# A change to a kernel

A Trainium2 kernel in raw Bass. Each change is traced through the code before it is run; then its result is given, and at the end why.

## The inputs

From the reference program:

~~~python
D_MODEL = 1024
BATCH = 1
SEQ = 256
DEPTH = 2
N_HEADS = 16
HEAD_DIM = D_MODEL // N_HEADS
N_A_LAYERS = DEPTH // 2
N_B_LAYERS = DEPTH - N_A_LAYERS
Q_BLOCK = 128
DILATED_GROUPS = ((128, 1), (512, 4), (2048, 16))
N_GROUPS = len(DILATED_GROUPS)
NUM_BUCKETS = 32
MAX_DISTANCE = 2048
D_FF = -(-8 * D_MODEL // (3 * 256)) * 256
RMS_EPS = 1e-6
NEG_INF = -1e30
kernel_name = "yoco_stickbreak_dilated_hybrid"
_drawn_inputs = setup_inputs
def setup_inputs(seed: int = 0) -> dict:
    key = jax.random.key(seed)
    ks = jax.random.split(key, 12)
    f32 = jnp.float32
    d = D_MODEL
    x = jax.random.normal(ks[0], (BATCH, SEQ, d), f32)
    norm_gains = 1.0 + 0.1 * jax.random.normal(ks[1], (DEPTH, 4, d), f32)
    w_qkv_a = jax.random.normal(ks[2], (N_A_LAYERS, d, 3 * d), f32) * d ** -0.5
    w_o_a = jax.random.normal(ks[3], (N_A_LAYERS, d, d), f32) * d ** -0.5
    g_kv = 1.0 + 0.1 * jax.random.normal(ks[4], (d,), f32)
    w_kv_b = jax.random.normal(ks[5], (d, N_GROUPS * 2 * d), f32) * d ** -0.5
    w_q_b = jax.random.normal(ks[6], (N_B_LAYERS, d, N_GROUPS * d), f32) * d ** -0.5
    w_o_b = jax.random.normal(ks[7], (N_B_LAYERS, d, d), f32) * d ** -0.5
    rel_bias = 0.5 * jax.random.normal(ks[8], (NUM_BUCKETS, N_HEADS), f32)
    w_gate_up = jax.random.normal(ks[9], (DEPTH, d, 2 * D_FF), f32) * d ** -0.5
    w_down = jax.random.normal(ks[10], (DEPTH, D_FF, d), f32) * D_FF ** -0.5
    return {"x": x, "norm_gains": norm_gains, "w_qkv_a": w_qkv_a, "w_o_a": w_o_a,
            "g_kv": g_kv, "w_kv_b": w_kv_b, "w_q_b": w_q_b, "w_o_b": w_o_b,
            "rel_bias": rel_bias, "w_gate_up": w_gate_up, "w_down": w_down}
def setup_inputs(seed=0):
    import zlib
    import numpy as np
    out = dict(_drawn_inputs(seed))
    spreads = {}
    factors = {}
    for name, (base, spread) in spreads.items():
        noise = np.random.default_rng([zlib.crc32(name.encode()), seed]).standard_normal(out[name].shape)
        drawn = base * np.exp(spread * noise) if base else spread * noise
        out[name] = __import__('jax').numpy.asarray(drawn.astype(out[name].dtype))
    for name, factor in factors.items():
        out[name] = (out[name] * factor).astype(out[name].dtype)
    return out
~~~

## The kernel

This version passes the check below. Parts that the changes do not touch are left out, as marked.

~~~python
import math
import numpy as np
import concourse.bass as bass
from concourse import mybir
from contextlib import ExitStack
D = 1024
SEQ = 256
P = 128
NT = SEQ // P
KT = D // P
NH = 16
DH = D // NH
PAIRS = NH // 2
# ... lines 14 to 16 left out
GROUPS = ((128, 1), (512, 4), (2048, 16))
NG = len(GROUPS)
R = GROUPS[1][1]
RUN = SEQ // R
# ... lines 21 to 23 left out
SCALE = DH ** -0.5
OUTSIDE = -1e30
LOWEST = -3e38
HALF = D // 2
UNIT = 2048
# ... lines 29 to 35 stand in the diff
B0 = FA0 + 3 * STEPS
WOB0 = B0 + 6 * PAIRS
FB0 = WOB0 + 4
UNITS = FB0 + 3 * STEPS
def shape_constants():
    i = np.arange(P)
    eye = np.eye(P, dtype=np.float32)
# ... lines 43 to 58 stand in the diff
    large = exact + (np.log(np.maximum(n, 1).astype(np.float32) / exact)
                     / math.log(MAX_DISTANCE / exact) * (BUCKETS - exact)).astype(np.int32)
    bucket = np.where(n < exact, n, np.minimum(large, BUCKETS - 1))
    select = (bucket[None, :] == np.arange(BUCKETS)[:, None]).astype(np.float32)
    return {"square": square, "mask": mask, "select": select}
def build(nc, x, norm_gains, w_qkv_a, w_o_a, g_kv, w_kv_b, w_q_b, w_o_b, rel_bias, w_gate_up, w_down,
# ... lines 65 to 67 left out
    ds = bass.ds
    x_dram = x[0].rearrange("(t p) d -> t p d", p=P)
    qkv_dram = w_qkv_a[0].rearrange("(k p) (c n) -> p c k n", p=P, c=3)
    q_dram = w_q_b[0].rearrange("(k p) (g n) -> p k g n", p=P, g=NG)
    kv_dram = w_kv_b.rearrange("(k p) (g c n) -> p c k g n", p=P, g=NG, c=2)
# ... lines 73 to 76 left out
    bias_rows = nc.dram_tensor("bias_rows", [NH, 2 * R - 1, 2 * RUN], F32, kind="Internal").ap()
    with ExitStack() as ctx:
        def sb(name, shape, dt=F32):
            return ctx.enter_context(nc.sbuf_tensor(name, shape, dt))
# ... lines 81 to 87 stand in the diff
        xt = sb("xt", [P, 2, KT, SEQ], F32R)
        xkv = sb("xkv", [P, 2, KT, SEQ], F32R)
        ot = sb("ot", [P, 2, KT, SEQ], F32R)
        xn = sb("xn", [P, NT, D])
# ... lines 92 to 98 stand in the diff
        expo = sb("expo", [P, 1])
        work = sb("work", [P, WORK])
        end = [0]
        def carve(n, at=None):
            end[0] = (end[0] if at is None else at) + n
            assert end[0] <= WORK
            return work[:, end[0] - n:end[0]]
# ... lines 106 to 112 stand in the diff
        ka = carve(SEQ)
        va = carve(NT * 2 * P).rearrange("p (t n) -> p t n", t=NT)
        later = carve(P)
        strict = carve(P)
        at = end[0]
        ell, spl, arg, wts = (carve(2 * WA).rearrange("p (h n) -> p h n", h=2) for _ in range(4))
# ... lines 119 to 121 left out
        squares_a = carve(D, at)
        xf = carve(KT * SEQ).rearrange("p (k s) -> p k s", k=KT)
        first_w = [raw[:, 1 + c, 0:KT * P].rearrange("p (k n) -> p k n", k=KT) for c in range(2)]
        post = carve(D, 0)
        delta = carve(D)
        squares = carve(D)
        silu = carve(NT * FC).rearrange("p (t n) -> p t n", t=NT)
# ... lines 129 to 141 stand in the diff
            return lambda n, t: stat[:, first + NT * n + t:first + NT * n + t + 1]
        x_sq, x_rs, h_sq0, h_sq1, h_rs = (column(8 * c) for c in range(5))
        h_sq = (h_sq0, h_sq1)
        peak, npeak, total, inv = (stat[:, 40 + 4 * c:44 + 4 * c] for c in range(4))
        ps = ctx.enter_context(nc.psum_tensor("ps", [P, 8 * 512], F32))
        def bank(b, lo=0, n=512):
            return ps[:, 512 * b + lo:512 * b + lo + n]
        def two_heads(b, n):
            return bank(b, 0, 2 * n).rearrange("p (h n) -> p h n", h=2)
        def banks(b, m, n):
            return ps[:, 512 * b:512 * (b + m)].rearrange("p (m n) -> p m n", m=m)[:, :, 0:n]
# ... lines 153 to 157 left out
        x_again = sem("x_again")
        x_in = [sem(f"x_in{t}") for t in range(NT)]
        eye_in, ones_in, later_in, strict_in, gain_in_s, bias_in, mask_in_s = (sem(n) for n in (
            "eye_in", "ones_in", "later_in", "strict_in", "gain_in", "bias_in", "mask_in"))
        post_in, band_in, bias_stored, out_stored = (sem(n) for n in (
            "post_in", "band_in", "bias_stored", "out_stored"))
# ... lines 164 to 166 left out
        x_made, delta_made, xsq_made, hsq_made, xrs_made, hrs_made, mean_made = (sem(n) for n in (
            "x_made", "delta_made", "xsq_made", "hsq_made", "xrs_made", "hrs_made", "mean_made"))
# ... lines 169 to 178 left out
        job_done, qkb_made, vb_made, q1_done = (sem(n) for n in ("job_done", "qkb_made", "vb_made", "q1_done"))
        block_done, low_made, low_used = (sem(n) for n in ("block_done", "low_made", "low_used"))
        bias_made, s_done, sum_made, peak_made, prob_made, inv_made, norm_made, pt_done, pt_made, pvb_done = (
            sem(n) for n in ("bias_made", "s_done", "sum_made", "peak_made", "prob_made", "inv_made", "norm_made",
# ... lines 183 to 190 left out
        def size(s):
            return KT * P if s < WOA0 else 4 * NG * P if B0 <= s < WOB0 else UNIT
        def parts(s):
            if B0 <= s < WOB0:
                return NG
            first = FA0 if s < B0 else FB0
            n = s - first
            is_down = n >= 2 and (n - 2) % 3 == 2 or n == 3 * STEPS - 1
            return 1 if n < 0 or is_down else 2
        def arrived(s):
# ... lines 201 to 213 stand in the diff
            if n == 2:
                return 8 + 4 * t + k // 2 + 1
            return (4 if n == 1 else 16) + 2 * t + k // 4 + 1
        @block.sync
        def _(sp):
            def load(s, j, shape, src):
                dst = raw[:, s % RAW, 0:size(s)]
                if s >= RAW:
                    sp.wait_ge(lo_made, j * 6 + (s - RAW + 1))
                elif s >= 1:
                    sp.wait_ge(first_used, s)
                d, n = shape(dst), parts(s)
                for c in range(n):
                    sp.dma_start(d[:, :, c, :] if n > 1 else d, src[:, :, c, :] if n > 1 else src
                                 ).then_inc(landed[s % RAW], 16)
            def query_key_a(p, j, cs=range(2)):
                for c in cs:
                    load(query_a(p) + c, j, lambda r: r.rearrange("p (k n) -> p k n", k=KT),
                         qkv_dram[:, c, :, ds(j * (2 * P) + p * P, P)])
            def half_values_a(h, j):
                k4, cols = slice(4 * (h % 2), 4 * (h % 2) + 4), ds(j * (2 * P) + h // 2 * (2 * P), 2 * P)
                load(value_a(h), j, lambda r: r.rearrange("p (k n) -> p k n", k=4), qkv_dram[:, 2, k4, cols])
# ... lines 236 to 238 left out
            def pair_b(p, j):
                for n, c in enumerate((2, 1, 0) if p == 0 else (0, 1, 2)):
                    for half in range(2):
                        k4, cols = slice(4 * half, 4 * half + 4), ds(j * P + p * P, P)
                        load(B0 + 6 * p + 2 * n + half, j,
                             lambda r: r.rearrange("p (k g n) -> p k g n", k=4, g=NG),
                             q_dram[:, k4, :, cols] if c == 0 else kv_dram[:, c - 1, k4, :, cols])
# ... lines 246 to 249 left out
            def two_rows(s, j, src):
                load(s, j, lambda r: r.rearrange("p (k n) -> p k n", k=2), src)
            def swiglu(l, s0):
                gate_up(l, s0, 0, 0)
                with sp.Fori(0, (STEPS - 1) // 2) as j:
                    for i in (1, 2):
                        gate_up(l, s0 + 3 * i - 1, i, j)
                        two_rows(s0 + 3 * i + 1, j, down_dram[l][:, ds(j * 4 + 2 * (i - 1), 2), :])
                two_rows(s0 + 3 * STEPS - 1, 0, down_dram[l][:, 2 * STEPS - 2:2 * STEPS, :])
            sp.dma_start(eye[:, :], square[:, 0, :]).then_inc(eye_in, 16)
            for t in range(NT):
                sp.dma_start(xn[:, t, :], x_dram[t]).then_inc(x_in[t], 16)
            sp.dma_start(first_w[0][:, 0:4], qkv_dram[:, 0, 0:4, 0:P]).then_inc(first_in[0], 16)
            sp.dma_start(first_w[0][:, 4:8], qkv_dram[:, 0, 4:8, 0:P]).then_inc(first_in[1], 16)
            sp.dma_start(first_w[1], qkv_dram[:, 1, :, 0:P]).then_inc(first_in[2], 16)
            half_values_a(0, 0)
            sp.dma_start(ones[:, :], square[:, 3, :]).then_inc(ones_in, 16)
            sp.dma_start(select_in[0:BUCKETS, :], select).then_inc(bias_in, 16)
            sp.dma_start(rel_in[0:BUCKETS, :], rel_bias).then_inc(bias_in, 16)
            sp.dma_start(later, square[:, 1, :]).then_inc(later_in, 16)
            sp.dma_start(strict, square[:, 2, :]).then_inc(strict_in, 16)
            half_values_a(1, 0)
            sp.dma_start(mask_in, mask).then_inc(mask_in_s, 16)
            step_a(1, 0)
            step_a(2, 0)
            with sp.Fori(0, 2) as j:
# ... lines 276 to 278 left out
            for u in range(4):
                two_rows(WOA0 + u, 0, wo_dram[0][:, 2 * u:2 * u + 2, :])
# ... lines 281 to 287 stand in the diff
                pair_b(1, j)
            for u in range(4):
                two_rows(WOB0 + u, 0, wo_dram[1][:, 2 * u:2 * u + 2, :])
            swiglu(1, FB0)
# ... lines 292 to 301 stand in the diff
            def root(dst, src, made, more=0.0):
                pool.tensor_scalar(dst, src, more, EPS, ALU.add, ALU.add).then_inc(mean_made, 1)
# ... lines 304 to 310 left out
            def stats(b):
                for t in range(NT):
                    root_h(b, t)
                for t in range(NT):
                    pool.wait_ge(xsq_made, NT * (b + 1) + t + 1)
                    root(x_rs(b + 1, t), x_sq(b + 1, t), xrs_made)
            def load_post(row):
                pool.dma_start(post, row.broadcast_to([P, D])).then_inc(post_in, 16)
            def head_bias(b, h):
                static = isinstance(h, int)
# ... lines 321 to 341 stand in the diff
                pool.wait_ge(xsq_made, t + 1)
                root(x_rs(0, t), x_sq(0, t), xrs_made)
            pool.wait_ge(eye_in, 16)
            pool.wait_ge(xrs_made, NT)
            for t in range(NT):
                inst = pool.tensor_scalar(ob[:, t, :], eye[:, :], x_rs(0, t), None, ALU.mult)
            inst.then_inc(diag_made, 1)
            pool.wait_ge(bias_out_made, 1)
            found = bias_out[0:NH, :].rearrange("p (r n) -> p r n", r=R)
            pool.dma_start(bias_rows[:, R - 1:2 * R - 1, 0:2 * RUN - 1], found[:, :, 1:2 * RUN]).then_inc(bias_stored, 16)
            pool.dma_start(bias_rows[:, 0:R - 1, 0:2 * RUN - 1], found[:, 1:R, 0:2 * RUN - 1]).then_inc(bias_stored, 16)
# ... lines 353 to 373 left out
        def _(act):
            def hi(s, j=0):
                act.wait_ge(landed[s % RAW], j * (16 * (parts(s) + parts(s + RAW))) + arrived(s))
# ... lines 377 to 380 left out
            def square_h(b, t, last, halves=range(2)):
                for half in halves:
# ... lines 383 to 389 left out
                    cols = slice(HALF * half, HALF * half + HALF)
                    act.activation(squares[:, cols], ps[:, D * t + HALF * half:D * t + HALF * half + HALF], ACT.Square,
                                   scale=D ** -0.5, accum_out=h_sq[half](b, t)).then_inc(hsq_made, 1)
# ... lines 393 to 397 left out
            def cut_x(n, t, first_bank, dst, gain, ks=range(KT)):
                for k in ks:
                    if k % 4 == 0:
                        act.wait_ge(xt_done, x_turned(n, t, k))
                    act.activation(dst[:, 0, k, P * t:P * t + P], bank(first_bank + k // 4, P * (k % 4), P), ACT.Copy,
                                   scale=gains[:, KT * gain + k:KT * gain + k + 1]).then_inc(xt_hi, 1)
            def cut_xkv(t, ks=range(KT)):
                for k in ks:
                    if k % 2 == 0:
                        act.wait_ge(xt_done, x_turned(2, t, k))
                    act.activation(xkv[:, 0, k, P * t:P * t + P], x_block(k, t), ACT.Copy,
                                   scale=gains[:, KT * 8 + k:KT * 8 + k + 1]).then_inc(xt_hi, 1)
# ... lines 410 to 426 left out
            def attend_a(a, j, between, ahead=None):
# ... lines 428 to 432 left out
                act.activation(ell, ell, ACT.Exp, scale=-1.0).then_inc(exp_made, 1)
                act.wait_ge(exp_made, j * 2 + a + 1)
                act.activation(ell, ell, ACT.Ln, bias=1.0).then_inc(ell_made, 1)
                if ahead is not None:
                    ahead()
                if a % 2 == 0:
                    act.wait_ge(w_used, j * 6 + value_a(a + 1) + 1)
                    act.wait_ge(*((pva_done, j * 2 + a) if a else (xrs_made, NT)))
                    for t in range(NT):
                        inst = act.activation(va[:, t, :], bank(2, 2 * P * t, 2 * P), ACT.Copy, scale=x_rs(0, t))
                    inst.then_inc(va_made, 1)
                act.wait_ge(spl_masked, j * 2 + a + 1)
                act.activation(spl_cut[0], spl, ACT.Copy).then_inc(spl_hi, 1)
                between[0]()
                act.wait_ge(stay_made, j * 2 + a + 1)
                act.activation(wts, arg, ACT.Exp).then_inc(wts_made, 1)
                between[1]()
# ... lines 450 to 462 stand in the diff
                    act.wait_ge(w_used, j * 12 + B0 + 6 * p + 2 * (n // 3) + 2)
                else:
# ... lines 465 to 467 left out
                act.activation(low, bank(BLOCK_BANK[n], SEQ, SEQ), ACT.Copy).then_inc(low_made, 1)
            def value_b(p, j, t):
# ... lines 470 to 472 left out
                        act.wait_ge(pvb_done, j * 2 + p - 1)
                else:
# ... lines 475 to 486 stand in the diff
                late = p == 1 and isinstance(j, int)
                hi(s + 4, jj)
# ... lines 489 to 508 left out
            def silu_of(l, s, i, j, t):
# ... lines 510 to 515 left out
                act.activation(silu[:, t, :], bank(4 + t, 0, FC), ACT.Silu, scale=x_rs(2 * l + 1, t)
# ... lines 517 to 545 left out
            act.activation(gains[:, :], bank(3, 0, 9 * KT), ACT.Copy).then_inc(gain_made, 1)
# ... lines 547 to 549 left out
            for half in range(2):
# ... lines 551 to 553 left out
                act.activation(xt[:, 0, ks, :], xf[:, ks, :], ACT.Copy).then_inc(xt_hi, 4 * NT)
            for u in range(2, 6):
                hi(A0 + u)
                if u == 3:
# ... lines 558 to 560 left out
                    act.activation(ones_r, ones[:, :], ACT.Copy).then_inc(exact_made, 1)
# ... lines 562 to 605 left out
            swiglu(1, FB0, [UNITS - 1])
            silu_of(1, UNITS - 4, STEPS - 1, 0, 1)
            for t in range(NT):
# ... lines 609 to 615 stand in the diff
                dve.wait_ge(hi_made, j * 6 + s + 1)
                n, c = size(s), s % CUT
                dve.tensor_tensor(w_lo[:, c, 0:n], raw[:, s % RAW, 0:n], w_hi[:, c, 0:n].bitcast(F32), ALU.subtract
# ... lines 619 to 642 left out
            def scale_h(b, t, halves=range(2)):
                dve.wait_ge(post_in, 16 * (b + 1))
                for half in halves:
                    n, cols = 2 * (NT * b + t) + half + 1, slice(HALF * half, HALF * half + HALF)
# ... lines 647 to 649 left out
                    dve.tensor_tensor(delta[:, cols], bank(2 * t + half), post[:, cols], ALU.mult
                                      ).then_inc(delta_made, 1)
            def update(b, t, halves=range(2)):
                for half in halves:
                    n, cols = 2 * (NT * b + t) + half + 1, slice(HALF * half, HALF * half + HALF)
                    if b == 0 and t == 0 and half == 0:
                        dve.wait_ge(x_again, 16 * R)
# ... lines 657 to 659 left out
                    dve.scalar_tensor_tensor(xn[:, t, cols], delta[:, cols], h_rs(b, t), xn[:, t, cols],
                                             ALU.mult, ALU.add).then_inc(x_made, 1)
# ... lines 662 to 672 left out
            def make_diagonal(n):
                dve.wait_ge(xrs_made, NT * n + NT)
                for t in range(NT):
                    inst = dve.tensor_scalar(ob[:, t, :], eye[:, :], x_rs(n, t), None, ALU.mult)
                inst.then_inc(diag_made, 1)
            def take_rows(use):
                dve.wait_ge(rows_done, use)
# ... lines 680 to 692 stand in the diff
            def scores_a(a, j):
                z = banks(3, 2, WA)
                dve.wait_ge(ell_made, j * 2 + a + 1)
                dve.scalar_tensor_tensor(spl, z, 0.0, ell, ALU.max, ALU.add).then_inc(spl_made, 1)
# ... lines 697 to 701 left out
            def stay_a(a, j):
                dve.wait_ge(arg_made, j * 2 + a + 1)
                dve.wait_ge(r_done, j * 2 + a + 1)
                for lo_, n, b in ((0, SEQ, 5), (SEQ, P, 6)):
                    part = arg[:, :, lo_:lo_ + n]
                    inst = dve.tensor_tensor(part, part, two_heads(b, n), ALU.subtract)
# ... lines 708 to 726 left out
            rows2 = rows[:, :].rearrange("p (g n) -> p g n", g=1).broadcast_to([P, 2, SEQ])
            def two(b):
                return bank(b).rearrange("p (g n) -> p g n", g=2)
            def take_first_pair():
                dve.wait_ge(job_done, 2)
                dve.tensor_tensor(kb[:, 0:2, :], two(0), rows2, ALU.mult).then_inc(qkb_made, 1)
                lo(B0 + 6)
                dve.wait_ge(job_done, 3)
                dve.tensor_tensor(kb[:, 2, :], bank(1, 0, SEQ), rows[:, :], ALU.mult)
                dve.scalar_tensor_tensor(qb[:, 0, :], bank(1, SEQ, SEQ), SCALE, rows[:, :], ALU.mult, ALU.mult
# ... lines 737 to 739 left out
                dve.scalar_tensor_tensor(qb[:, 1, :], bank(0, 0, SEQ), SCALE, rows[:, :], ALU.mult, ALU.mult)
                dve.wait_ge(w_used, B0 + 6)
                dve.scalar_tensor_tensor(qb[:, 2, :], bank(1, 0, SEQ), SCALE, rows[:, :], ALU.mult, ALU.mult
                                         ).then_inc(qkb_made, 1)
            def take_block(p, j, n):
# ... lines 745 to 747 left out
                dve.tensor_tensor(whole, bank(BLOCK_BANK[n], 0, SEQ), low, ALU.add).then_inc(low_used, 1)
                dve.wait_ge(low_used, count)
                if n < NG:
                    inst = dve.scalar_tensor_tensor(qb[:, n, :], whole, SCALE, rows[:, :], ALU.mult, ALU.mult)
                else:
                    inst = dve.tensor_tensor(kb[:, n - NG, :], whole, rows[:, :], ALU.mult)
                inst.then_inc(qkb_made, 1)
# ... lines 755 to 761 stand in the diff
                dve.wait_ge(bias_made, h + 2)
                dve.wait_ge(s_done, h + 1)
# ... lines 764 to 766 left out
                dve.wait_ge(s_done, h + 2)
# ... lines 768 to 770 left out
                for hh in range(2):
                    cols = slice(2 * hh, 2 * hh + 2)
                    dve.wait_ge(sum_made, h + hh + 1)
                    dve.tensor_scalar(npeak[:, cols], peak[:, cols], -1.0, None, ALU.mult).then_inc(peak_made, 1)
            def normalize(a, j, hh):
                h = j * 4 + 2 * a + hh
                cols = slice(2 * hh, 2 * hh + 2)
                dve.wait_ge(prob_made, h + 1)
# ... lines 779 to 790 stand in the diff
                    outputs_b(p - 2, j)
                peaks(p - 1, j)
# ... lines 793 to 808 left out
            def gated(l, i, j, t):
# ... lines 810 to 813 left out
                dve.scalar_tensor_tensor(hid[:, t, :], bank(4 + t, FC, FC), x_rs(2 * l + 1, t), silu[:, t, :],
                                         ALU.mult, ALU.mult).then_inc(hid_made, 1)
            def cut_hidden(l, i, j):
                n, k = l * STEPS + i, hidden_at(i)
                src = two(6)
                dve.wait_ge(ht_done, j * 2 + n + 1)
                dve.tensor_copy(ot[:, 0, k, :], src).then_inc(ht_hi, 1)
# ... lines 821 to 851 left out
            def square_first(t):
# ... lines 853 to 855 left out
                dve.tensor_tensor_reduce(out=squares_a, in0=xn[:, t, :], in1=xn[:, t, :], scale=1.0 / D, scalar=0.0,
                                         op0=ALU.mult, op1=ALU.add, accum_out=x_sq(0, t)).then_inc(xsq_made, 1)
# ... lines 858 to 872 left out
            dve.tensor_copy(bias_out[0:NH, :], ps[0:NH, 3 * 512:4 * 512]).then_inc(bias_out_made, 1)
# ... lines 874 to 901 left out
            dve.tensor_copy(mask_b[:, :], mask_in).then_inc(mask_made, 1)
# ... lines 903 to 946 left out
        def _(pe):
            mm = nc.tensor.matmul
# ... lines 949 to 960 left out
            def transpose_x(n, t, first_bank, halves=range(2)):
                for half in halves:
                    pe.wait_ge(x_made, 2 * (NT * (n - 1) + t) + half + 1)
                    for k in range(4 * half, 4 * half + 4):
                        to = x_block(k, t) if n == 2 else bank(first_bank + half, P * (k % 4), P)
# ... lines 966 to 1002 left out
            def values_a(h, j, ks=range(4)):
# ... lines 1004 to 1010 left out
                for k in ks:
                    for t in range(NT):
                        out, xs = bank(2, 2 * P * t, 2 * P), [xt[:, n, 4 * half + k, P * t:P * t + P] for n in range(2)]
                        mm(out, xs[0], w[0][:, k, :], start=not half and k == 0 and t == 0, stop=False,
                           skip_group_check=True)
# ... lines 1016 to 1030 left out
            def outputs_a(a, j):
# ... lines 1032 to 1035 left out
                for hh in range(2):
                    out = ps[DH * hh:DH * hh + DH, 7 * 512:7 * 512 + SEQ]
                    v = P * (a % 2) + DH * hh
                    mm(out, va[:, 0, v:v + DH], wts[:, hh, 0:SEQ], start=True, stop=False,
                       skip_group_check=True)
# ... lines 1041 to 1139 left out
            def columns_b(p, jj, c, g, b, col):
                x_ = xt if c == 0 else xkv
                for k in range(KT):
# ... lines 1143 to 1150 left out
                    if g == NG - 1 and k % 4 == 3:
                        inst.then_inc(w_used, 1)
                return inst
            def wide_b(p, jj, c, g, b):
                x_, first = xt if c == 0 else xkv, B0 + 6 * p + 2 * c
                w = [cut_unit(first + half, k=4, g=NG) for half in range(2)]
                both = bank(b).rearrange("p (n s) -> p n s", n=2)
                for k in range(KT):
                    if k % 4 == 0:
                        pe.wait_ge(lo_made, jj * 6 + first + k // 4 + 1)
                    mm(both, w[k // 4][0][:, k % 4, g, :], x_[:, :, k, :], start=k == 0, stop=False, skip_group_check=True)
                for k in range(KT):
                    inst = mm(bank(b, 0, SEQ), w[k // 4][1][:, k % 4, g, :], x_[:, 0, k, :], start=False, stop=k == KT - 1,
                              skip_group_check=True)
                    if g == NG - 1 and k % 4 == 3:
                        inst.then_inc(w_used, 1)
                return inst
            def values_b(p, jj, t, ks=range(KT)):
                for k in ks:
# ... lines 1170 to 1175 left out
                    inst = by_x(bank(t, 0, NG * P),
                                [xkv[:, n, k, P * t:P * t + P] for n in range(2)], [v[:, k % 4, :] for v in w], k == 0, k == KT - 1)
                    if t == 1 and k % 4 == 3:
                        inst.then_inc(w_used, 1)
                if t == 0 and k == KT - 1:
# ... lines 1181 to 1229 stand in the diff
                if p >= 2:
                    outputs_b(a - 1, j)
                scores_b(a, j)
                pe.wait_ge(vb_made, j * 4 + 2 * p - 1)
                wide_b(p, jj, 0, 0, 0).then_inc(block_done, 1)
                pe.wait_ge(vb_made, j * 4 + 2 * p)
# ... lines 1236 to 1247 left out
            def keep_busy(n):
                for _ in range(n):
                    mm(bank(2, 0, SEQ), rows[:, 0:P], rows[:, :], start=True, stop=True)
# ... lines 1251 to 1254 left out
            pe.transpose(bank(3, 0, 9 * KT), gain_in[0:9 * KT, :], eye[0:9 * KT, 0:9 * KT]).then_inc(gain_done, 1)
            for t in range(NT):
                pe.wait_ge(x_in[t], 16)
                for k in range(KT):
                    inst = pe.transpose(bank(4 + k // 2, SEQ * (k % 2) + P * t, P), xn[:, t, P * k:P * k + P], eye[:, :])
# ... lines 1260 to 1311 left out
            pe.wait_ge(vb_made, 1)
# ... lines 1313 to 1315 left out
            pe.wait_ge(vb_made, 2)
# ... lines 1317 to 1328 left out
            pe.wait_ge(vb_made, 2 * PAIRS)
# ... lines 1330 to 1343 left out
def kernel(**inputs):
# ... lines 1345 to 1348 left out
    for name, a in [(n, inputs[n]) for n in NAMES] + list(shape_constants().items()):
        a = np.ascontiguousarray(a)
        arrays[f"in_{name}"] = a
        args.append(nc.dram_tensor(f"in_{name}", a.shape, mybir.dt.from_np(a.dtype), kind="ExternalInput").ap())
    args.append(nc.dram_tensor("out_x", (1, SEQ, D), mybir.dt.float32, kind="ExternalOutput").ap())
    build(nc, *args)
    return run_bass_kernel_spmd(nc, [arrays], core_ids=[0]).results[0]["out_x"]
~~~

## The check

Each version is built for the chip and then run in the instruction-level simulator with its race detector on. The run must end, and the outputs must be finite and agree with the reference within bounds. A version can fail by a data race, a semaphore race, a deadlock, NaN or inf, wrong values, a read of memory that it has not written, or a refusal by the build. The simulator fills memory that was never written with NaN and refuses most reads of bytes that still belong to an earlier tile.

## Change 1, to the kernel above

~~~diff
--- before.py
+++ after.py
@@ -29,7 +29,10 @@
 RAW = 3
 CUT = 6
 WORK = 6848
-WB = SEQ + (NG - 1) * RUN
+HR = P // R
+OWN = [(NG - 1) * HR * (t + 1) for t in range(NT)]
+WB = [P * (t + 1) + OWN[t] for t in range(NT)]
+WS = sum(WB)
 A0 = -2
 WOA0 = A0 + 3 * PAIRS
 FA0 = WOA0 + 4
@@ -43,16 +46,18 @@
     later = (i[:, None] > i[None, :]).astype(np.float32)
     strict = (i[:, None] < i[None, :]).astype(np.float32)
     square = np.stack([eye, later, strict, np.ones((P, P), np.float32)], 1)
-    token = R * (np.arange(SEQ) % RUN) + np.arange(SEQ) // RUN
-    own = RUN * (i[:, None] // RUN) + np.arange(RUN)[None, :]
-    every = np.broadcast_to(np.arange(SEQ)[None, :], (P, SEQ))
+    place = np.arange(SEQ)
+    token = P * (place // P) + R * (place % HR) + place % P // HR
+    own = HR * (i[:, None] // HR) + np.arange(HR)[None, :]
     parts = []
-    for t, g, keys in ((0, 0, every), (0, 1, own), (0, 2, own), (1, 0, every)):
-        window, dilation = GROUPS[g]
-        dist = token[P * t:P * t + P, None] - token[keys]
-        seen = (dist >= 0) & (dist % dilation == 0) & (dist // dilation <= window // dilation)
-        parts.append(np.where(seen, 0.0, OUTSIDE))
-    parts.append(np.zeros((P, NG * 2 * P - SEQ - WB)))
+    for t in range(NT):
+        blocks = [(0, np.broadcast_to(place[None, :P * (t + 1)], (P, P * (t + 1))))]
+        blocks += [(g, P * u + own) for u in range(t + 1) for g in range(1, NG)]
+        for g, keys in blocks:
+            window, dilation = GROUPS[g]
+            dist = token[P * t:P * t + P, None] - token[keys]
+            seen = (dist >= 0) & (dist % dilation == 0) & (dist // dilation <= window // dilation)
+            parts.append(np.where(seen, 0.0, OUTSIDE))
     mask = np.concatenate(parts, 1).astype(np.float32)
     n = np.maximum((R * (np.arange(2 * RUN)[None, :] - RUN) + np.arange(R)[:, None]).reshape(-1), 0)
     exact = BUCKETS // 2
@@ -81,7 +86,9 @@
         def sem(name):
             return ctx.enter_context(nc.semaphore(name))
         bands = [bass.AP(bias_rows.tensor, bias_rows.offset + 2 * RUN * r,
-                         [[(2 * R - 1) * 2 * RUN, NH], [1, RUN], [2 * RUN, R], [1, RUN]]) for r in range(R)]
+                         [[(2 * R - 1) * 2 * RUN, NH], [1, HR], [HR, NT], [2 * RUN, R], [1, RUN]]) for r in range(R)]
+        own_bands = bass.AP(bias_rows.tensor, bias_rows.offset + 2 * RUN * (R - 1),
+                            [[(2 * R - 1) * 2 * RUN, NH], [1, HR], [HR, NT], [1, RUN]])
         raw = sb("raw", [P, RAW, UNIT])
         w_hi = sb("w_hi", [P, CUT, UNIT], F32R)
         w_lo = sb("w_lo", [P, CUT, UNIT], F32R)
@@ -92,7 +99,7 @@
         eye = sb("eye", [P, P])
         ones = sb("ones", [P, P])
         gains = sb("gains", [P, 9 * KT])
-        mask_b = sb("mask_b", [P, NG * 2 * P], BF16)
+        mask_b = sb("mask_b", [P, WS], BF16)
         rows = sb("rows", [P, SEQ])
         ob = sb("ob", [P, NT, P])
         stat = sb("stat", [P, 56])
@@ -106,7 +113,7 @@
         gain_in = carve(P, 0)
         select_in = carve(R * 2 * RUN)
         rel_in = carve(NH)
-        mask_in = carve(NG * 2 * P)
+        mask_in = carve(WS)
         bias_out = carve(R * 2 * RUN)
         WA = 3 * P
         qa = carve(SEQ)
@@ -129,13 +136,15 @@
         hid = carve(NT * FC).rearrange("p (t n) -> p t n", t=NT)
         qb = carve(NG * SEQ, 0).rearrange("p (g n) -> p g n", g=NG)
         kb = carve(NG * SEQ).rearrange("p (g n) -> p g n", g=NG)
-        vb = [carve(NT * NG * P).rearrange("p (t n) -> p t n", t=NT) for _ in range(2)]
-        prob = [carve(NT * WB) for _ in range(2)]
+        vb = [carve(NT * P).rearrange("p (t n) -> p t n", t=NT) for _ in range(2)]
+        vown = [carve(R * P).rearrange("p (r n) -> p r n", r=R) for _ in range(2)]
+        TURNED = (0, SEQ, 2 * SEQ, SEQ + P)
+        TW = 2 * SEQ + P
+        prob = [carve(TW) for _ in range(2)]
         turned = prob
-        both_bias = carve(SEQ + WB + 2 * WB)
-        bias = [both_bias[:, (SEQ + WB) * b:(SEQ + WB) * b + 2 * WB] for b in range(2)]
+        bias = [carve(WS) for _ in range(2)]
         band = carve(NT * SEQ).rearrange("p (t s) -> p t s", t=NT)
-        own_band = carve(RUN).rearrange("p (o n) -> p o n", o=1)
+        own_band = carve(NT * RUN).rearrange("p (t n) -> p t n", t=NT)
         whole = carve(SEQ)
         low = ob[:, :, :].rearrange("p t n -> p (t n)")
         def column(first):
@@ -201,13 +210,13 @@
             return 16 * sum(parts(u) for u in range(s % RAW, s + 1, RAW))
         def store(queue, t, half, r):
             cols = slice(HALF * half, HALF * half + HALF)
-            queue.dma_start(by_residue(out[0])[2 * t + r][:, cols], xn[RUN * r:RUN * r + RUN, t, cols]
+            queue.dma_start(by_residue(out[0])[r, t][:, cols], xn[HR * r:HR * r + HR, t, cols]
                             ).then_inc(out_stored, 16)
         BLOCK_BANK = (0, 1, 2, 3, 2, 3)
         def hidden_at(i):
             return slice(2, 4) if i == STEPS - 1 else slice(0, 2)
         def by_residue(v):
-            return v.rearrange("(m r) d -> r m d", r=R)
+            return v.rearrange("(t m r) d -> r t m d", t=NT, r=R)
         def x_block(k, t, tiles=1):
             return bank(4 + k // 2, SEQ * (k % 2) + P * t, P * tiles)
         def x_turned(n, t, k):
@@ -281,7 +290,8 @@
             sp.wait_ge(xt_done, 4)
             sp.wait_ge(xsq_made, NT)
             for r in range(R):
-                sp.dma_start(xn[RUN * (r % 2):RUN * (r % 2) + RUN, r // 2, :], by_residue(x[0])[r]).then_inc(x_again, 16)
+                sp.dma_start(xn[HR * r:HR * r + HR, :, :], by_residue(x[0])[r].rearrange("t m d -> m t d")
+                             ).then_inc(x_again, 16)
             swiglu(0, FA0)
             pair_b(0, 0)
             with sp.Fori(0, PAIRS - 1) as j:
@@ -292,10 +302,9 @@
             for t in range(NT):
                 for half in range(2):
                     sp.wait_ge(x_made, 6 * NT + 2 * t + half + 1)
-                    store(sp, t, half, 0)
-                    if t == 0:
-                        store(sp, t, half, 1)
-            sp.wait_ge(out_stored, 64 * NT)
+                    for r in range(R - 2 * t):
+                        store(sp, t, half, r)
+            sp.wait_ge(out_stored, 16 * 2 * R * NT)
         @block.gpsimd
         def _(pool):
             means = [0]
@@ -321,21 +330,28 @@
                 if not static or h >= 1:
                     pool.wait_ge(bias_made, h)
                 for r in range(R):
-                    pool.dma_start(band[RUN * (r % 2):RUN * (r % 2) + RUN, r // 2, :].rearrange("p (c n) -> p c n", c=R),
-                                   bands[r][ds(h, 1)].rearrange("h m c n -> (h m) c n")).then_inc(band_in, 16)
-                for r in range(2):
-                    pool.dma_start(own_band[RUN * r:RUN * r + RUN, 0, :],
-                                   bands[r][ds(h, 1)][:, :, R - 1 - r, :].rearrange("h m n -> (h m) n")
+                    at_ = slice(HR * r, HR * r + HR)
+                    for t in range(NT):
+                        pool.dma_start(band[at_, t].rearrange("p (c n) -> p c n", c=R),
+                                       bands[r][ds(h, 1)][:, :, t].rearrange("h m c n -> (h m) c n")).then_inc(band_in, 16)
+                    pool.dma_start(own_band[at_], own_bands[ds(h, 1)].rearrange("h m t n -> (h m) t n")
                                    ).then_inc(band_in, 16)
-                pool.wait_ge(band_in, (h * 16 + 16) * (R + 2))
+                pool.wait_ge(band_in, (h * 16 + 16) * (R * (NT + 1)))
                 if not static or h >= 2:
                     pool.wait_ge(sum_made, h - 1)
-                turned_band = band[:, :, ::-1]
-                ends = [v.rearrange("p (a n) -> p a n", n=WB)[:, :, 0:SEQ] for v in (bias[b], mask_b[:, :])]
-                own = [v[:, SEQ:WB].rearrange("p (g n) -> p g n", g=2) for v in (bias[b], mask_b[:, :])]
-                pool.tensor_tensor(ends[0], ends[1], turned_band, ALU.add)
-                pool.tensor_tensor(own[0], own[1], own_band[:, 0:1, ::-1].broadcast_to([P, 2, RUN]), ALU.add
-                                   ).then_inc(bias_made, 1)
+                def part(v, t):
+                    first = WB[0] * t
+                    every = v[:, first:first + P * (t + 1)].rearrange("p (u c n) -> p u c n", u=t + 1, c=R)
+                    own = v[:, first + P * (t + 1):first + WB[t]].rearrange("p (u g n) -> p u g n", u=t + 1, g=NG - 1)
+                    return every, own
+                for t in range(NT):
+                    to, blocked = part(bias[b], t), part(mask_b, t)
+                    distances = band[:, t, ::-1].rearrange("p (c u n) -> p u c n", c=R, u=NT)
+                    pool.tensor_tensor(to[0], blocked[0], distances[:, 0:t + 1], ALU.add)
+                    distances = own_band[:, t:t + 1, ::-1].rearrange("p o (u n) -> p u o n", u=NT)
+                    inst = pool.tensor_tensor(to[1], blocked[1], distances[:, 0:t + 1].broadcast_to(
+                        [P, t + 1, NG - 1, HR]), ALU.add)
+                inst.then_inc(bias_made, 1)
             pool.memset(expo[:, :], -0.5).then_inc(expo_made, 1)
             pool.wait_ge(expo_made, 1)
             for t in range(NT):
@@ -450,13 +466,13 @@
             def attend_b(a, j, hh):
                 act.wait_ge(peak_made, j * 4 + 2 * a + hh + 1)
                 for t in range(NT):
-                    c, cols = 2 * hh + t, slice(WB * t, WB * t + WB)
+                    c, cols = 2 * hh + t, slice(WB[0] * t, WB[0] * t + WB[t])
                     inst = act.activation(prob[hh][:, cols], prob[hh][:, cols], ACT.Exp, bias=npeak[:, c:c + 1],
                                           accum_out=total[:, c:c + 1])
                 inst.then_inc(prob_made, 1)
             def transposed_b(a, j, hh):
                 act.wait_ge(pt_done, j * 4 + 2 * a + hh + 1)
-                act.activation(turned[hh], ps[:, 512 * (4 + 2 * hh):512 * (4 + 2 * hh) + NT * WB], ACT.Copy
+                act.activation(turned[hh], ps[:, 512 * (4 + 2 * hh):512 * (4 + 2 * hh) + TW], ACT.Copy
                                ).then_inc(pt_made, 1)
             def low_b(p, j, n):
                 if n % 3 == 2:
@@ -475,12 +491,15 @@
                     act.wait_ge(w_used, j * 12 + B0 + 6 * p + 6 if p else B0 + 2)
                 if p == 0:
                     act.wait_ge(xrs_made, NT * 2 + t + 1)
-                v, src = (a.rearrange("p (g n) -> p g n", g=NG) for a in (vb[p % 2][:, t, :], bank(t, 0, NG * P)))
-                even, odd = slice(0, RUN), slice(RUN, P)
-                act.activation(v[even, 0:2], src[even, 0:2], ACT.Copy, scale=x_rs(2, t)[even])
-                act.activation(v[odd, 0:3:2], src[odd, 0:3:2], ACT.Copy, scale=x_rs(2, t)[odd])
-                act.activation(v[odd, 1], src[even, 2], ACT.Copy, scale=x_rs(2, t)[even])
-                act.activation(v[even, 2], src[odd, 1], ACT.Copy, scale=x_rs(2, t)[odd]).then_inc(vb_made, 1)
+                src = bank(t, 0, NG * P).rearrange("p (g n) -> p g n", g=NG)
+                act.activation(vb[p % 2][:, t, :], src[:, 0], ACT.Copy, scale=x_rs(2, t))
+                for r in range(R):
+                    tokens = slice(HR * r, HR * r + HR)
+                    for g in range(1, NG):
+                        row = HR * (2 * t + g - 1)
+                        inst = act.activation(vown[p % 2][row:row + HR, r], src[tokens, g], ACT.Copy,
+                                              scale=x_rs(2, t)[tokens])
+                inst.then_inc(vb_made, 1)
             def step_b(p, j):
                 s = B0 + 6 * p
                 jj = j * 2
@@ -609,7 +628,8 @@
                 square_h(3, t, UNITS - 1)
             for half in range(2):
                 act.wait_ge(x_made, 8 * NT - 1 + half)
-                store(act, NT - 1, half, 1)
+                for r in (2, 3):
+                    store(act, NT - 1, half, r)
         @block.vector
         def _(dve):
             def lo(s, j=0):
@@ -680,13 +700,13 @@
                 dve.tensor_copy(rows[:, :], bank(use, 0, SEQ)).then_inc(rows_made, 1)
                 dve.wait_ge(rows_made, use)
             def cut_ot(k, src, n):
-                hi_, lo_ = (ot[:, h, ds(k, 1), :].rearrange("p o (r m) -> p (o r) m", r=R) for h in range(2))
+                hi_, lo_ = (ot[:, h, ds(k, 1), :].rearrange("p o (t r m) -> p (o t) r m", t=NT, r=R) for h in range(2))
                 dve.tensor_copy(hi_, src).then_inc(ot_hi, 1)
                 dve.wait_ge(ot_hi, n)
                 dve.tensor_tensor(lo_, src, hi_.bitcast(F32), ALU.subtract).then_inc(ot_made, 1)
             def outputs_a(a, j):
                 dve.wait_ge(pva_done, j * 2 + a + 1)
-                cut_ot(j * 2 + a, bank(7, 0, SEQ).rearrange("p (m r) -> p r m", r=R), j * 2 + a + 1)
+                cut_ot(j * 2 + a, bank(7, 0, SEQ).rearrange("p (t m r) -> p t r m", t=NT, r=R), j * 2 + a + 1)
             def diagonals(buf):
                 return buf.rearrange("p h (b n) -> p h b n", n=P)[:, :, 0:3:2, :]
             strict4 = strict.rearrange("p (h b n) -> p h b n", h=1, b=1).broadcast_to([P, 2, 2, P])
@@ -755,7 +775,8 @@
             def scored(hh, t):
                 c = 2 * hh + t
                 return dve.tensor_tensor_reduce(
-                    out=prob[hh][:, WB * t:WB * t + WB], in0=bank(2 + 2 * hh + t, 0, WB), in1=bias[hh][:, SEQ * t:SEQ * t + WB],
+                    out=prob[hh][:, WB[0] * t:WB[0] * t + WB[t]], in0=bank(2 + 2 * hh + t, 0, WB[t]),
+                    in1=bias[hh][:, WB[0] * t:WB[0] * t + WB[t]],
                     scale=1.0, scalar=LOWEST, op0=ALU.add, op1=ALU.max, accum_out=peak[:, c:c + 1])
             def peaks(a, j):
                 h = j * 4 + 2 * a
@@ -779,12 +800,12 @@
                 dve.reciprocal(inv[:, cols], total[:, cols]).then_inc(inv_made, 1)
                 dve.wait_ge(inv_made, h + 1)
                 for t in range(NT):
-                    c, part = 2 * hh + t, prob[hh][:, WB * t:WB * t + WB]
+                    c, part = 2 * hh + t, prob[hh][:, WB[0] * t:WB[0] * t + WB[t]]
                     inst = dve.tensor_scalar(part, part, inv[:, c:c + 1], None, ALU.mult)
                 inst.then_inc(norm_made, 1)
             def outputs_b(a, j):
                 dve.wait_ge(pvb_done, j * 2 + a + 1)
-                cut_ot(j * 2 + a, bank(7, 0, SEQ).rearrange("p (r m) -> p r m", r=R), j * 2 + (PAIRS + a + 1))
+                cut_ot(j * 2 + a, bank(7, 0, SEQ).rearrange("p (t r m) -> p t r m", t=NT, r=R), j * 2 + (PAIRS + a + 1))
             def step_b(p, j):
                 s, jj = B0 + 6 * p, j * 2
                 if p >= 2:
@@ -1181,49 +1202,56 @@
                     inst.then_inc(job_done, 1)
             def scores_b(a, j):
                 heads = [slice(DH * hh, DH * hh + DH) for hh in range(2)]
-                def every(t, at_):
+                def every(t):
                     for hh, r in enumerate(heads):
-                        mm(bank(2 + 2 * hh + t, at_, SEQ), qb[r, 0, P * t:P * t + P], kb[r, 0, :],
+                        mm(bank(2 + 2 * hh + t, 0, P * (t + 1)), qb[r, 0, P * t:P * t + P], kb[r, 0, 0:P * (t + 1)],
                            start=True, stop=True, skip_group_check=True)
-                def own(t, g, at_):
-                    for run in range(2):
-                        tokens, to = slice(P * t + RUN * run, P * t + RUN * run + RUN), slice(RUN * run, RUN * run + RUN)
+                def own(t, g):
+                    for run in range(R):
+                        to = slice(HR * run, HR * run + HR)
+                        tokens = slice(P * t + HR * run, P * t + HR * run + HR)
                         for hh, r in enumerate(heads):
-                            inst = mm(bank(2 + 2 * hh + t, at_ + RUN * (g - 1), RUN)[to, :], qb[r, g, tokens],
-                                      kb[r, g, tokens], start=True, stop=True, skip_group_check=True)
+                            out_ = bank(2 + 2 * hh + t, P * (t + 1), OWN[t])[to, :].rearrange(
+                                "p (u g n) -> p u g n", u=t + 1, g=NG - 1)
+                            keys = kb[r, g, :].rearrange("p (u x) -> p u x", u=NT)
+                            inst = mm(out_[:, :, g - 1], qb[r, g, tokens], keys[:, 0:t + 1, to],
+                                      start=True, stop=True, skip_group_check=True)
                     return inst
                 pe.wait_ge(qkb_made, j * 12 + 6 * a + 3 if a else 2)
-                every(0, 0)
-                every(1, P)
+                every(0)
+                every(1)
                 if not a:
                     pe.wait_ge(qkb_made, 3)
                 for t in range(NT):
-                    own(t, 1, 0 if t else SEQ)
-                    own(t, 2, 0 if t else SEQ).then_inc(s_done, 1)
+                    own(t, 1)
+                    own(t, 2).then_inc(s_done, 1)
             def transpose_b(a, j, hh):
                 h = j * 4 + (2 * a + hh)
                 pe.wait_ge(norm_made, h + 1)
                 if hh:
                     pe.wait_ge(ot_made, j * 2 + (PAIRS + a))
                 for t in range(NT):
-                    for n in range(3):
-                        kind = n if t == 0 else (n + 2) % 3
-                        inst = pe.transpose(bank(4 + 2 * hh + kind // 2, SEQ * (kind % 2) + P * t, P),
-                                            prob[hh][:, WB * t + P * n:WB * t + P * n + P], eye[:, :])
+                    for n in range(t + 2):
+                        first, width = TURNED[0 if n == 0 else 1 if n <= t else 2 + t], OWN[t] if n > t else P
+                        at_ = 512 * (4 + 2 * hh) + first + (P * t if n == 0 else 0)
+                        inst = pe.transpose(ps[0:width, at_:at_ + P],
+                                            prob[hh][:, WB[0] * t + P * n:WB[0] * t + P * n + width], eye[:, :])
                 inst.then_inc(pt_done, 1)
             def outputs_b(a, j):
                 pe.wait_ge(vb_made, j * 4 + 2 * a + 2)
                 pe.wait_ge(pt_made, j * 4 + 2 * a + 2)
                 for kt in range(NT):
                     for hh in range(2):
-                        mm(bank(7, 0, SEQ)[DH * hh:DH * hh + DH, :], vb[a % 2][:, kt, DH * hh:DH * hh + DH],
-                           turned[hh][:, SEQ * kt:SEQ * kt + SEQ], start=kt == 0, stop=False, skip_group_check=True)
-                for r in range(R):
-                    for hh in range(2):
-                        v = P * (1 + r % 2) + DH * hh
-                        inst = mm(bank(7, RUN * r, RUN)[DH * hh:DH * hh + DH, :], vb[a % 2][:, r // 2, v:v + DH],
-                                  turned[hh][:, SEQ * 2 + RUN * r:SEQ * 2 + RUN * r + RUN],
-                                  start=False, stop=True, skip_group_check=True)
+                        mm(bank(7, P * kt, SEQ - P * kt)[DH * hh:DH * hh + DH, :], vb[a % 2][:, kt, DH * hh:DH * hh + DH],
+                           turned[hh][:, TURNED[kt]:TURNED[kt] + SEQ - P * kt], start=kt == 0, stop=False,
+                           skip_group_check=True)
+                for t in range(NT):
+                    for r in range(R):
+                        for hh in range(2):
+                            inst = mm(bank(7, P * t + HR * r, HR)[DH * hh:DH * hh + DH, :],
+                                      vown[a % 2][0:OWN[t], r, DH * hh:DH * hh + DH],
+                                      turned[hh][0:OWN[t], TURNED[2 + t] + HR * r:TURNED[2 + t] + HR * r + HR],
+                                      start=False, stop=True, skip_group_check=True)
                 inst.then_inc(pvb_done, 1)
             def step_b(p, j):
                 jj, a, before = j * 2, p - 1, j * 12 + 6 * (p - 1)
~~~

### Trace

**Step 1. The diff in order.**
- Constants: HR = 32, OWN = [64, 128], WB = [192, 384], WS = 576.
- Masks: new place-to-token order, and blocks per query tile t.
- DRAM patterns: `bands` gains a t dimension; `own_bands` is new.
- SBUF: `mask_b` and `mask_in` shrink to 576. `vb` shrinks, `vown` is new, `prob` becomes 640, `bias` 2×576, `own_band` 128.
- Order of tokens: `store`, `by_residue`, the `x_again` loads, `cut_ot`.
- Pool: 12 DMAs per head on `band_in`, then four adds.
- ACT: Exp ranges, a 640-column copy, `value_b` with 9 activations, stores of r = 2 and 3.
- DVE: ranges of `scored` and `normalize`.
- PE: `scores_b`, `transpose_b` and `outputs_b` on banks 2 to 7.

**Step 2. Does the B layout fit, and which buffers moved?** qb 0–768, kb –1536, vb –2048, vown –3072, prob –4352, bias –5504, band –6016, own_band –6144, whole –6400. WORK is 6848, so the assertion holds.

mask_in is now 656–1232, and the A buffers behind it move down by 192: bias_out 1232–1744, qa 1744–2000, ka –2256, va –2768, later –2896, strict –3024, ell –3792, spl –4560, arg –5328, wts –6096.

**Step 3. Do the moved ranges meet a reader that was clear before?** The SwiGLU buffers end at 4096 (post, delta, squares, then silu and hid of 512 each, since the down weights come 256 rows at a time). Bias prefetched during the first SwiGLU starts at 4352, so it is clear.

The bias range overlaps spl, arg and wts, as it did before. `own_band` now overlaps wts (6016–6096), where it was clear. `band` also lay over wts before, and the `band` DMAs come ahead in the same Pool routine, so one ordering covers both. The Pool call site is left out.

`delta` now touches ka, and `squares` touches strict. Both are written from the output projection, which PE finishes after all of `ot_made`; DVE reads strict and PE reads ka before that. `post` (0–1024) still stops short of bias_out. vb[1] now overlaps delta, but the values come from PE products of the updated x, after delta's last reader. These close through data dependence.

**Step 4. Token order.** place = 128t + 32r + m gives token 128t + 4m + r. `"(t m r) d -> r t m d"` agrees, with m = 32. The reload `xn[HR * r:HR * r + HR, :, :]` receives [32, 2, 1024] from `"t m d -> m t d"`. Four DMAs still give 64, which `x_again, 16 * R` requires.

For layer A, `cut_ot` takes source `(t m r)` into `(t r m)`; for layer B both sides are `t r m`. Shapes are [128, 2, 4, 32]. Three free dimensions already appear in `strict4`.

**Step 5. Output stores.** SP stores r 0–3 at t = 0 for both halves (8), then r 0–1 at t = 1 (4). ACT stores r 2–3 at t = 1 (4), after x_made 15 and 16. The total is 16 × 16 = 256, equal to `16 * 2 * R * NT`. No rectangle is missing or doubled.

**Step 6. Distances.** A stored row R−1+d, column i, holds distance 4(i−63)+d. The query (t, r, m) against key (u, c, n) needs row 3+r−c and i = 63+32(t−u)+m−n. `bands[r]` gives row r+c', column m+32t+n'. Reversal makes c' = 3−c and n' = 63−(32u+n), so both indices agree. The largest i is 31+32+63 = 126, the last stored column; column 127 was never written and is not read.

`own_bands` begins at row 3 and gives d = 0. The rearrange `"p (c u n) -> p u c n"` yields [128, t+1, 4, 32], like the mask part. The own part broadcasts [128, t+1, 1, 32] over two groups, in `(u g n)` order, which is the mask's order.

**Step 7. Pool counts.** Each head adds R·(NT+1) = 12 DMAs: head 0 waits 192, head 1 384, head 15 3072. Each wait is for the full sum with nothing later issued, so partial completions cannot stand in. Could the last add's increment leave an earlier add unfinished? Each Q7 core takes its 16 partitions of instructions in turn, and completion needs all eight, so `bias_made` covers the four. No add reads another's output.

**Step 8. Scores.** t = 0: every at columns 0–128, own at 128–192. t = 1: 0–256 and 256–384. Each lies inside one bank. `out_[:, :, g - 1]` is [32, t+1, 32], and keys `[:, 0:t + 1, to]` are [64, t+1, 32]. Outputs start at 0, 32, 64 and 96, legal column tiles by the Trainium skill's tensor engine page. Is a shared bank hit by two row tiles? Head 0 uses rows 0–63 with banks 2 and 3; head 1 uses rows 64–127 with banks 4 and 5. No. Nothing accumulates here, so clearing bits per quadrant is harmless.

`scored` reads WB[t] columns and writes prob 0–192 and 192–576, all 128 partitions filled by four runs.

**Step 9. Transposes.** t = 0: columns 0–128 to 0; columns 128–192 to 512, 64 rows. t = 1: 192–320 to 128, 320–448 to 256, 448–576 to 384. The last full block ends at 512, and the 64-row block lies at the start of the next bank, so no transpose crosses a bank.

Then ACT copies 640 columns on all 128 partitions, while rows 64–127 of bank 5 or 7, columns 0–128, are not written this time. Were they ever? Bank 5 received scores for head 1, t = 1, on all rows just before. Bank 7 received both halves from layer A's `outputs_a`, and later from `outputs_b`. They hold finite old values. Ordering: bank 7 is guarded by `ot_made` before the hh = 1 transposes, and the next writes wait `pt_made`. The stale rows are not consumed either, since the t = 0 product reads only `turned[hh][0:OWN[t], ...]`, rows 0–63.

**Step 10. Values.** `row = HR * (2 * t + g - 1)`: 0, 32 at t = 0 and 64, 96 at t = 1, the same u, g order as the transposed own rows. Source and scale both start at 32r; the output starts at a quadrant. Four r by two g by 32 rows fill vown completely after both tiles. ScalarE's queue is FIFO, and the last activation raises `vb_made`. Reuse of the pair buffer keeps `pvb_done, j * 2 + p - 1`.

**Step 11. PV sums.** kt = 0 starts over columns 0–256, so every column's bit is set. kt = 1 adds 128–256 from TURNED 256–384. Own products add 32 columns each at 128t+32r from 512 or 384 plus 32r. Contraction lengths 64 and 128 agree on both operands. Head 1's start clears only quadrants 2 and 3, leaving head 0's bits alone.

**Step 12. Mask meaning.** Dilations 4 and 16 keep the same residue mod 4, hence the same run r in each tile u ≤ t. Future tile u = 1 for t = 0 is entirely masked anyway, so dropping it changes nothing. Every query keeps its own token, so total is positive.

**Step 13. Weighing.** No fault was found. The riskiest access is ACT's full-height 640-column copy over half-written rows; it closes by the earlier full-height writes and by `0:OWN[t]`. What remains is the left-out Pool call site for the moved buffers and a builder rule on 64×32 tiles. The forecast is a pass.

Verdict before the run: it passes the check (chance of passing: 86 in 100).

### Result

The version failed with a data race.

~~~text
RaceCondition: Single-core race (core 0)
WRITE(work) without proper synchronization with prior op WRITE(work) which is Activation instruction #190, but this WRITE is only synchronized with Activation instructions through #179.
Prior Instruction I-1164 : ACT Activation out=[dt.float32@work_set+2048:[[6848, 32], [1, 128]]] in=[dt.float32@ps_set+128:[[4096, 32], [1, 128]], 0, dt.float32@stat_set+12:[[56, 32], [1, 1]], 0] func=ActivationFunctionType.Copy 
Current Instruction I-1174 : ACT Activation wait:S[x_made]>=8 out=[dt.float32@work_set+2048:[[6848, 128], [1, 1024]], dt.float32@stat_set+5:[[56, 128], [1, 1]]] in=[dt.float32@xn_set+1024:[[2048, 128], [1, 1024]], 0, 0.03125, 0] func=ActivationFunctionType.Square  update:S[xsq_made]++1
~~~

## Trying a fix

The prior op, #190, is `value_b(0, j, 0)`: source `ps`+128 is bank 0, g = 1, scale `stat`+12 is `x_rs(2, 0)`, and its output at 2048 is `vown[0]` (2048–2560). The current op writes `squares` (2048–3072) for x_sq(2, 1), `stat`+5, after x_made 8. ACT issues it between the two tiles' value copies and waits for nothing after #179, so it also destroys tile 0's values. Before the change tile 0 filled `vb[0]` at 1536–1920, clear of `squares`; the new `vown` carve moved part of it to 2048. The r = 0–3, g = 2 copies share the slip. One repair puts `vown[0]` outside `squares`. Carving `vown` after `prob` puts it at 3328–4352, and `prob` at 2048–3328, whose first write needs both tiles' x_rs.

~~~diff
--- before.py
+++ after.py
@@ -138,8 +138,8 @@
         kb = carve(NG * SEQ).rearrange("p (g n) -> p g n", g=NG)
         vb = [carve(NT * P).rearrange("p (t n) -> p t n", t=NT) for _ in range(2)]
-        vown = [carve(R * P).rearrange("p (r n) -> p r n", r=R) for _ in range(2)]
         TURNED = (0, SEQ, 2 * SEQ, SEQ + P)
         TW = 2 * SEQ + P
         prob = [carve(TW) for _ in range(2)]
+        vown = [carve(R * P).rearrange("p (r n) -> p r n", r=R) for _ in range(2)]
         turned = prob
         bias = [carve(WS) for _ in range(2)]
~~~

The carve total stays 6400, and `bias` still begins at 4352. `prob` over `squares` is ordered by xsq_made, xrs_made, the row scales, qkb_made and s_done. `vown` now overlies silu and hid, whose readers precede the down products and therefore the updated x behind the values. The second SwiGLU follows the last PV products. The remaining risk is a later fault that this early stop hid, such as the `band` prefetch or the half-written transposes. Chance of passing: 82 in 100.

The patched version passed the check.

The run confirms that `prob` at 2048–3328 and `vown` at 3328–4352 close the race and expose no second fault; the patched version was not run on a chip. The orders that the try gives for the two new places rest partly on left-out lines, such as the x-squaring routine and the PE products that raise `rows_done`; there the evidence is the run. It cures the fault, adds no wait and gives up no part of the change. All eight tile 0 copies met `squares`, not just the reported one and "the r = 0–3, g = 2 copies". Issuing tile 0's copies after tile 1's Square, with a wait, would also mend it but lose the early copy.

## Why change 1 failed

The rule comes from the message: two overlapping writes need synchronization even when ScalarE issues both. Before the change the layout protected these lines, since only the t = 1 part of `vb[0]` reached past 2048.

A chip would be harmed: the Trainium skill's PSUM page calls ScalarE's queue strict FIFO, so the later Square destroys the t = 0 values before PV reads them. A semaphore alone would not save them.

The trace in hindsight. Step 3 went wrong. It compared `squares` with `strict` and vb[1] with delta, but never set step 2's own `vown` range against `squares`. It closed with "the values come from PE products of the updated x", treating x as finished in one piece.

The printed wait `act.wait_ge(xrs_made, NT * 2 + t + 1)` is per tile: values of tile 0 need only count 5, while tile 1's statistics give 6. That, with the overlapping carve ranges, should have raised the question whether tile 1's squaring still followed. The x-squaring routine and the call order are not printed, so the suspicion was available, though its ordering was confirmed only by the message.

Step 10 checked that `vown` was filled and cited ScalarE's FIFO for `vb_made`, but looked at no later scratch write on that engine. Step 13 therefore ranked the wrong access as riskiest. The layout sums in step 2 recount correctly, and the patched version keeps their total of 6400.

To carry over. When a change re-carves aliased scratch, intersect every new buffer with every older view of the same columns, discarded elementwise outputs included, and check each tile's first write against the last scratch use, read or write, that any other tile still has to make.
